# A change to a kernel

A Trainium2 kernel in raw Bass. Each change is traced through the code before it is run; then its result is given, and at the end why.

## The inputs

From the reference program:

~~~python
D_MODEL = 1024
BATCH = 1
SEQ = 128
DEPTH = 2
DEC_BATCH = 1
DEC_SEQ = 256
PAST_LEN = 128
GRID_W = 64
A_HEADS = 4
A_DH = 64
A_DV = 128
B_HEADS = 8
B_DH = 64
NA_ROWS = 8
NA_COLS = 16
C_HEADS = 4
C_DK = 64
C_DV = 128
RET_CHUNK = 128
N_BRANCH = 3
N_EXPERTS = 16
EXPERT_FF = 1024
EC_FACTOR = 2
ROPE_BASE = 10000.0
EPS = 1e-6
Q_BLOCK = 128
NEG_INF = -1e30
A_QK = A_HEADS * 2 * A_DH
A_V = A_HEADS * A_DV
B_W = B_HEADS * B_DH
C_QK = C_HEADS * C_DK
C_V = C_HEADS * C_DV
D_IN = 2 * A_QK + A_V + 3 * B_W + 2 * C_QK + 2 * C_V + N_BRANCH * D_MODEL
kernel_name = 'hybrid_diffusion_trunk_step'
~~~

The reference program's inputs, by name, type and shape:

~~~text
x_prompt: float32 [1, 128, 1024]
x_sample: float32 [1, 256, 1024]
cache_a_k: float32 [1, 2, 128, 4, 2, 64]
cache_a_v: float32 [1, 2, 128, 4, 128]
cache_b_k: float32 [1, 2, 128, 8, 64]
cache_b_v: float32 [1, 2, 128, 8, 64]
state_c_fwd: float32 [1, 2, 4, 64, 128]
state_c_bwd: float32 [1, 2, 4, 64, 128]
c: float32 [1, 1024]
c_ctx: float32 [1024]
w_mod: float32 [2, 1024, 6144]
b_mod: float32 [2, 6144]
norm_mix: float32 [2, 1024]
norm_ffn: float32 [2, 1024]
w_in: float32 [2, 1024, 7680]
diff_lambda: float32 [2, 4, 64]
diff_norm: float32 [2, 512]
na_rpb: float32 [2, 8, 15, 31]
ret_decay: float32 [2, 2, 4]
ret_norm: float32 [2, 512]
w_proj_a: float32 [2, 512, 1024]
w_proj_b: float32 [2, 512, 1024]
w_proj_c: float32 [2, 512, 1024]
w_out: float32 [2, 1024, 1024]
w_router: float32 [2, 1024, 16]
w_exp_gate: float32 [2, 16, 1024, 1024]
w_exp_up: float32 [2, 16, 1024, 1024]
w_exp_down: float32 [2, 16, 1024, 1024]
norm_final: float32 [1024]
~~~

## The kernel

This version passes the check below. Parts that the changes do not touch are left out, as marked.

~~~python
import math
from contextlib import ExitStack
import numpy as np
import concourse.bass as bass
from concourse import mybir
F32 = mybir.dt.float32
ALU = mybir.AluOpType
ACT = mybir.ActivationFunctionType
AX_X = mybir.AxisListType.X
P = 128
D = 1024
KD = D // P
NBLK = 3
T = NBLK * P
# ... lines 15 to 20 left out
HEADS_C = 4
# ... lines 22 to 26 left out
QUAD = 4
QUADS = NE // QUAD
SLOTS = 32
ROWS = CAP_LAT + CAP_CTX
# ... lines 31 to 33 left out
SLAB = 512
# ... lines 35 to 37 left out
CHAIN_MODS = 3
# ... lines 39 to 92 left out
    layer = np.zeros((DEPTH, 2), np.float32)
    for l in range(DEPTH):
        lam_init = 0.8 - 0.6 * math.exp(-0.3 * l)
        layer[l] = lam_init, 1.0 - lam_init
    return t, layer
def build(nc, x_in, cvec, cache_kT, cache_v, state_in_dram, w_mod, layer_vectors, layer_scalars,
# ... lines 99 to 103 left out
    with ctx:
# ... lines 105 to 108 left out
        dense = sb("dense", [P, DENSE])
        silu_c = sb("silu_c", [P, KD, 32])
        modT_all = sb("modT", [P, DEPTH, 48, 2])
# ... lines 112 to 116 left out
        square_mem = sb("square", [P, T + SLAB])
        square = square_mem[:, 0:2 * T].rearrange("p (u t) -> p u t", u=2)
# ... lines 119 to 141 left out
        decay_t = sb("decay_t", [P, 4, 8])
# ... lines 143 to 147 left out
        state0 = sb("state0", [P, 2, 2, P])
# ... lines 149 to 155 left out
        ones = c_("ones")
# ... lines 157 to 159 left out
        v_rows = dense[:, 24 * T:24 * T + 9 * SLAB].rearrange("p (m b e) -> p m b e", m=3, b=NBLK)
# ... lines 161 to 173 left out
        c_raw = a_free[:, 0:2 * T].rearrange("p (u t) -> p u t", u=2)
# ... lines 175 to 190 left out
        xgT = dense[:, 4096:4096 + KD * QUAD * ROWS + 16]
# ... lines 192 to 203 left out
        SUMS_Y = [dense[:, 4608:5632], decay_cols, dense[:, 10768:11792]]
        SUMS_Z = [dense[:, 9744:10768], dense[:, 11792:12816], dense[:, 12816:13840]]
        GATE_SUMS = {11: SUMS_X, 12: SUMS_Z, 13: SUMS_X, 14: SUMS_Z}
# ... lines 207 to 227 left out
        psum = ctx.enter_context(nc.psum_tensor("psum", [P, 8, SLAB], F32))
        Z = [0, 1]
        S = [2, 3]
        TR = [4, 7]
        O = [5, 6]
# ... lines 233 to 237 left out
        def sem(name, per_layer=0):
            s = ctx.enter_context(nc.semaphore(name))
            counts.append((s, per_layer))
            return s
        counts = []
        def from_layer(layer):
            def at(s, n):
                return layer * [k for other, k in counts if other is s][0] + n
# ... lines 246 to 253 left out
        chain_in = [sem(f"chain_in{i}") for i in range(CHAIN_MODS)]
# ... lines 255 to 265 left out
        z_read = sem("z_read")
# ... lines 267 to 272 left out
        state_in = sem("state_in", 16)
# ... lines 274 to 325 left out
        st_ev = sem("st_ev", 1)
        st1_ready = sem("st1_ready", 4)
        att_full = sem("att_full", 4)
# ... lines 329 to 336 stand in the diff
        crs_read = sem("crs_read", 4)
        c_done = sem("c_done", 4)
# ... lines 339 to 382 left out
        V, A_, G, M = nc.vector, nc.scalar, nc.gpsimd, nc.tensor
        def chain(eng, s):
            n = 0
            def then(ins):
                nonlocal n
                n += 1
                ins.then_inc(s, 1)
                eng.wait_ge(s, n)
# ... lines 391 to 412 left out
        def a_fill(l):
            m = DENSE_MODS[l]
            return [[("z", l, Z_FIRST + t)] for t in range(11)] + [
                [("mod", l, m[0]), ("mod", l, m[1])], [("modT", l, m[0]), ("mod", l, m[2])], [("modT", l, m[1]), ("modT", l, m[2])]]
        def b_fill(l):
            m = DENSE_MODS[l]
            steps = [[("norm", l, t), ("z", l, 22 + t)] for t in range(4)] + [[("z", l, 26)], [("z", l, 27)]]
            steps += [[("z", l, 28), ("mod", l, m[3]), ("mod", l, m[4])], [("z", l, 29)], [("z", l, 30)], [("modT", l, m[3]), ("mod", l, m[5])],
                      [("z", l, 31)], [("z", l, 32)]]
            if len(m) == 7:
                return steps + [[("modT", l, m[4]), ("mod", l, m[6])], [("modT", l, m[5]), ("modT", l, m[6])]]
            return steps + [[("modT", l, m[4])], [("modT", l, m[5])]]
        A_FILL = [a_fill(l) for l in range(DEPTH)]
        B_FILL = [b_fill(l) for l in range(DEPTH)]
        assert all(len(steps) == A_STEPS for steps in A_FILL)
        assert all(len(steps) == A_STEPS for steps in B_FILL)
        def chain_fill(l):
# ... lines 430 to 436 stand in the diff
                + [y for step in A_FILL[l] + B_FILL[l] for y in step] + CHAIN_FILL[l]]
        def f_of(kind, l, i):
            return FILL.index((kind, l, i))
        DENSE_FILLERS = [f_of("mod", l, 10) for l in range(DEPTH)]
        def filler_bank(f):
            if FILL[f] in (("z", 0, 2), ("z", 0, 3)):
                return O[FILL[f][2] - 2]
# ... lines 444 to 450 stand in the diff
        LAST_SUMS = {("branch", 4): 32, ("gate", 6): 36}
        MERGED_ORDER = [0, 2, 1, 3, 4, 6, 5, 7]
        def mod_rows(l, j):
# ... lines 454 to 460 stand in the diff
            return (square, tmp)[DENSE_MODS[l].index(j) % 2].rearrange("p u t -> p (u t)")[:, 0:SLAB]
        def mod_parts(j):
            return mod_columns[:, 32 * j:32 * j + 32]
        FIRST_SLABS = [[("mod", 0), ("mod", 2), ("mod", 1), ("w_in", 0), ("mod", 3)], [("mod", 1), ("mod", 3), ("w_in", 0)]]
        SLABS = [FIRST_SLABS[l] + [("w_in", j) for j in range(1, 6)] + [("mod", j) for j in DENSE_MODS[l][0:MODS_IN_A]]
                 + [("w_in", 6), ("w_in", 7), ("mod", DENSE_MODS[l][3]), ("mod", DENSE_MODS[l][4]), ("w_in", 8)] + [("mod", j) for j in DENSE_MODS[l][5:]]
# ... lines 467 to 471 left out
        def slab_source(l, n):
            kind, j = SLABS[l][n]
            w = [w_pa, w_pb, w_pc][j] if kind == "branch" else {"mod": w_mod, "w_in": w_in, "w_out": w_out}[kind]
# ... lines 475 to 525 left out
        def wait_slab_free(eng, l, n):
            at = from_layer(l)
            kind, j = SLABS[l][n]
            if kind == "mod":
                eng.wait_ge(z_full, f_of("mod", l, j) + 1)
            elif kind == "w_in" and j < 9:
                last_group = max(g for g, (slab, _, _) in enumerate(Z_GROUPS) if slab == j)
                eng.wait_ge(z_full, f_of("z", l, last_group) + 1)
# ... lines 534 to 543 left out
        with nc.Block() as block:
            @block.sync
            def _(sp):
# ... lines 547 to 565 left out
                for layer in range(DEPTH):
# ... lines 567 to 571 left out
                    def load_spare():
# ... lines 573 to 575 left out
                        sp.wait_ge(c_done, at(c_done, HEADS_C))
# ... lines 577 to 589 left out
                    def buffer_free(i):
                        if i < EARLY:
                            sp.wait_ge(c_done, at(c_done, HEADS_C))
# ... lines 593 to 608 left out
                    for n in range(after_first if layer == 0 else 0, len(SLABS[layer])):
# ... lines 610 to 619 left out
                        if n == after_first + 2:
                            sp.dma_start(vc_rows, cache_v[layer]).then_inc(values_in, 16)
                            sp.dma_start(w_r[:], w_router[layer]).then_inc(router_in, 16)
                            sp.dma_start(state0[:], state_in_dram[layer]).then_inc(state_in, 16)
# ... lines 624 to 655 left out
                    for i in [3, 4, 5] + list(range(EXPERT_BUFFERS, len(IN_PLACES))):
                        if i in CHAIN_AT[0:len(CHAIN[layer])]:
                            l, j = CHAIN[layer][CHAIN_AT.index(i)]
                            sp.wait_ge(z_full, f_of("mod", l, j) + 1)
# ... lines 660 to 675 left out
            def _(pool):
                link = chain(pool, pool_link)
                def add_squares(layer, mixer):
                    at = from_layer(layer)
                    pool.wait_ge(sq_ready, at(sq_ready, mixer * KD + 2))
                    G.tensor_tensor(sum_sq, squared[0], squared[1], ALU.add).then_inc(sq_added, 2)
                    for k in range(2, ADDED[layer, mixer]):
                        pool.wait_ge(sq_added, added_by(layer, mixer) + k)
                        pool.wait_ge(sq_ready, at(sq_ready, mixer * KD + k + 1))
                        G.tensor_tensor(sum_sq, sum_sq, squared[k % 4], ALU.add).then_inc(sq_added, 1)
                add_squares(0, 0)
                for layer in range(DEPTH):
# ... lines 688 to 693 left out
                    G.tensor_tensor(in_decay[:], in_decay[:], bwd_decay[:], ALU.add).then_inc(in_decay_ready, 1)
                    pool.wait_ge(bias_in, at(bias_in, 32))
                    for b in bias:
                        rows = b.rearrange("p h (r c) -> p (h r) c", c=GRID_W)
                        G.tensor_tensor(rows, rows, c_("window").unsqueeze(1).to_broadcast([P, 32, GRID_W]), ALU.add).then_inc(bias_ready, 1)
                    pool.wait_ge(cg_exp, at(cg_exp, 1))
                    G.tensor_scalar(cg_sig, cg_sig, 1.0, None, ALU.add).then_inc(cg_one, 1)
# ... lines 701 to 737 left out
                    pool.wait_ge(att_full, at(att_full, HEADS_C))
# ... lines 739 to 742 left out
                    pool.wait_ge(co_full, at(co_full, HEADS_C))
                    first_sums(lambda th, kh: z_quarter(1, th, kh), Z_SUMS[1])
                    last_sum(lambda th, kh: z_quarter(1, th, kh))
                    pool.wait_ge(att_ready, at(att_ready, HEADS_C))
                    pool.wait_ge(c_done, at(c_done, HEADS_C))
# ... lines 748 to 762 left out
                    G.memset(xgT[:, KD * QUAD * ROWS:KD * QUAD * ROWS + 16], 0.0).then_inc(rows_zero, 1)
# ... lines 764 to 769 left out
            def _(pe):
                def norm_part(bank, mixer, k, of_layer=None):
# ... lines 772 to 774 left out
                    M.matmul(psum[:, bank, 0:T], ones, squared[k % 4], start=k == added and k < KD - 1, stop=k == KD - 1).then_inc(sq_summed, 1)
# ... lines 776 to 788 left out
                for layer in range(DEPTH):
# ... lines 790 to 797 left out
                    def bank_free(f):
                        if f >= 2:
                            pe.wait_ge(z_read, f - 1)
                        return filler_bank(f)
                    def keep_busy(times):
                        for _ in range(times):
                            M.matmul(psum[:, S[0], 0:P], ident, ones, start=True, stop=True)
                    def mod_slab(l, j, halves=(0, 1)):
                        f = f_of("mod", l, j)
# ... lines 807 to 810 left out
                        else:
                            n = SLABS[l].index(("mod", j))
# ... lines 813 to 815 left out
                        for half in halves:
                            for q in range(4):
                                k = 4 * half + q
                                last = M.matmul(psum[32 * q:32 * q + 32, bank, :], silu_c[:, k, :], w[:, k, :],
                                                start=half == 0, stop=half == 1)
                        if halves[-1]:
# ... lines 822 to 828 stand in the diff
                    def z_first_half(g):
                        n = SLABS[layer].index(("w_in", 0))
                        if g == 0:
                            first_half_here(n)
                        for k in range(KD // 2):
                            if g == 0:
                                chunk_ready_wait(pe, layer, k)
                            M.matmul(psum[:, filler_bank(f_of("z", layer, g)), 0:T], ring[:, n % RING, k, g * P:(g + 1) * P], hT[:, k, :],
                                     start=k == 0, stop=False)
                    def z_group(l, g):
                        slab, j, kind = Z_GROUPS[g]
                        n = SLABS[l].index(("w_in", slab))
                        f = f_of("z", l, g)
# ... lines 842 to 856 left out
                    def a_norm(l, t):
                        f = f_of("norm", l, t)
                        pe.wait_ge(a_sq, at(a_sq, t + 1))
                        M.matmul(psum[:, bank_free(f), 0:T], ones, square[:, t % 2, :], start=True, stop=True).then_inc(z_full, 1)
                    def fill(step):
                        for kind, l, i in step:
                            {"mod": mod_slab, "modT": mod_transposed, "z": z_group, "norm": a_norm}[kind](l, i)
# ... lines 864 to 956 left out
                    def gate(m):
# ... lines 958 to 960 left out
                        if m == 0:
                            pe.wait_ge(z_read, DENSE_FILLERS[layer])
                        else:
                            pe.wait_ge(gate_exp, at(gate_exp, m))
                        for k in range(KD):
                            last = M.matmul(psum[:, Z[1], 0:T], ring[:, n_gate % RING, k, (m % 4) * P:(m % 4 + 1) * P], hT[:, k, :],
                                            start=k == 0, stop=k == KD - 1)
                        last.then_inc(gate_full, 1)
                    gate(0)
# ... lines 970 to 975 stand in the diff
                                            k_dec[:, kind, h * 64:(h + 1) * 64], v_rows[:, 2, b, h * P:(h + 1) * P], start=True, stop=True)
                        if kind % 2:
                            last.then_inc(st_full, 1)
                    def c_att(h):
# ... lines 980 to 983 left out
                        for b in range(NBLK):
                            blk = slice(b * P, (b + 1) * P)
                            last = M.matmul(psum[:, S[h % 2], blk], zT[part, CK + c, blk], zT[part, CQ + c, blk], start=True, stop=True)
                        last.then_inc(att_full, 1)
                    def c_out(h):
                        c, i = divmod(h, 2)
                        part = slice(64 * i, 64 * i + 64)
                        pe.wait_ge(att_ready, at(att_ready, h + 1))
# ... lines 992 to 997 stand in the diff
                        for b in range(NBLK):
                            out = psum[:, O[h % 2], b * P:(b + 1) * P]
                            last = M.matmul(out, v_rows[:, 2, b, h * P:(h + 1) * P], att[:, h % 2, b * P:(b + 1) * P], start=True, stop=b == 0)
                            if b:
                                for d in range(2):
# ... lines 1003 to 1015 stand in the diff
                            pe.wait_ge(crs, at(crs, h))
                        M.matmul(psum[:, TR[1], 0:T], ones, square[:, h % 2, :], start=True, stop=True).then_inc(cvar_full, 1)
                    n_proj = SLABS[layer].index(("branch", 0))
                    for m in range(KD):
                        if m < HEADS_C:
                            c_att(m)
# ... lines 1022 to 1030 stand in the diff
                        else:
                            gate(m)
                            pe.wait_ge(br_read, at(br_read, m))
                        w = slab_into(layer, n_proj)
                        for k in range(4):
                            last = M.matmul(psum[:, Z[0], 0:T], w[:, k, m * P:(m + 1) * P], zT[:, AQ + k, :], start=k == 0, stop=k == 3)
                        last.then_inc(br_full, 1)
                    def pair_product(kind, bank, side, weights, tokens):
                        cols = slice(side * TOKENS, (side + 1) * TOKENS)
                        chunks = tokens.shape[1]
                        for k in range(chunks):
                            last = M.matmul(psum[:, bank, cols], weights(k), tokens[:, k, :], start=k == 0, stop=k == chunks - 1)
# ... lines 1043 to 1047 left out
                    def pair(kind, u):
# ... lines 1049 to 1051 left out
                        if kind == "gate":
                            j = 11 + u // 2
                            quarter = lambda kh, nh: gate_weights(gate_quarter(layer, j, kh, nh), u)
                            sums = [gate_weights(in_chunks(x, 4), u) for x in GATE_SUMS[j]]
# ... lines 1056 to 1058 left out
                        else:
                            quarter = lambda kh, nh: branch_weights(branch_quarter(layer, branch, kh, nh), u)
                            sums = [branch_weights(x.rearrange("p (k h n) -> p k h n", k=2, h=2), u) for x in SUMS_Y]
# ... lines 1062 to 1064 left out
                            if u == 0:
                                pe.wait_ge(c_done, at(c_done, HEADS_C))
# ... lines 1067 to 1100 left out
                    for j in range(KD):
# ... lines 1102 to 1117 left out
                        if j == 1:
                            pe.wait_ge(router_in, at(router_in, 16))
                            pe.wait_ge(mod2_ready, at(mod2_ready, 1))
                            pe.wait_ge(co_read, at(co_read, 4))
# ... lines 1122 to 1152 left out
                    M.matmul(psum[CTX_ROWS, TR[1], 0:P], aff[:, 0, :], ident, start=True, stop=True)
                    for b in range(1, NBLK):
                        last = transpose(psum[LAT_ROWS, TR[1], (b - 1) * P:b * P], aff[:, b, :])
                    last.then_inc(affT_full, 1)
                    pe.wait_ge(z_read, f_of(*CHAIN_FILL[layer][0]) + 1)
# ... lines 1158 to 1160 left out
                    fill(CHAIN_FILL[layer][1:EARLY_CHAIN[layer]])
# ... lines 1162 to 1164 left out
                    M.matmul(psum[:, TR[1], 0:NE], place[CTX_ROWS, 0:P], ident[CTX_ROWS, CTX_ROWS], start=True, stop=True, is_transpose=True)
                    for b in range(1, NBLK):
# ... lines 1167 to 1173 stand in the diff
                        pe.wait_ge(pick_ready, at(pick_ready, quad + 1))
                        if quad == 0:
                            pe.wait_ge(z_read, f_of(*CHAIN_FILL[layer][EARLY_CHAIN[layer] - 1]) + 1)
# ... lines 1177 to 1180 left out
                        for half in range(2):
                            chunks = range(4 * half, 4 * half + 4)
                            for k in chunks:
                                for b in (1, 2):
                                    last = M.matmul(psum[:, XG[half], (k % 4) * P:(k % 4 + 1) * P], x_rows[:, b, k * P:(k + 1) * P],
                                                    pick[:, b].rearrange("p e s -> p (e s)"), start=b == 1, stop=b == 2)
                            last.then_inc(xg_full, 1)
                            for k in chunks:
                                last = M.matmul(psum[:, XG[2 + half], (k % 4) * HALF:(k % 4 + 1) * HALF], x_rows[:, 0, k * P:(k + 1) * P],
# ... lines 1190 to 1224 left out
                    def up_product(expert):
                        if expert >= 1:
                            pe.wait_ge(hid_ready, at(hid_ready, expert))
                        else:
                            pe.wait_ge(z_read, ALL_FILLERS[layer])
# ... lines 1230 to 1264 left out
                    def scatter(quad):
# ... lines 1266 to 1271 left out
                        for n in range(KD):
# ... lines 1273 to 1276 left out
                                pe.wait_ge(sc_read, at(sc_read, KD * quad + n - 3))
                            cols = slice((n % 4) * P, (n % 4 + 1) * P)
# ... lines 1279 to 1284 stand in the diff
                        quad, nth = divmod(e, QUAD)
                        if e + 1 < NE:
                            gate_product(e + 1)
# ... lines 1288 to 1301 left out
                norm_sum(TR[0], 0, DEPTH)
            @block.scalar
            def _(sc):
                link = chain(sc, act_link)
                def squares(layer, mixer):
                    at = from_layer(layer)
                    first = mixer * KD
                    for k in range(KD):
# ... lines 1310 to 1317 left out
                        A_.activation(squared[k % 4], xT[:, k, :], ACT.Square).then_inc(sq_ready, 1)
# ... lines 1319 to 1324 left out
                for layer in range(DEPTH):
                    at = from_layer(layer)
                    modT, scale_mix, scale_ffn = modT_all[:, layer], scale_mix_all[:, layer], scale_ffn_all[:, layer]
# ... lines 1328 to 1339 left out
                    def read_mod(l, j):
# ... lines 1341 to 1346 left out
                        A_.activation(mod_rows(l, j), psum[:, filler_bank(f), :], ACT.Copy).then_inc(z_read, 1)
                    def read_modT(l, j):
                        f = f_of("modT", l, j)
                        sc.wait_ge(z_full, f + 1)
                        A_.activation(mod_parts(j).rearrange("p (c q g) -> p c q g", c=4, q=4),
                                      psum[:, filler_bank(f), :].rearrange("p (c q w) -> p c q w", c=4, q=4)[:, :, :, 0:2],
                                      ACT.Copy).then_inc(z_read, 1)
                    def read_z(l, g):
# ... lines 1355 to 1357 left out
                        if kind == "rows":
                            mixer = {2: 0, 5: 1, 7: 2}[slab]
                            A_.activation(v_rows[:, mixer, j, :], psum[:, filler_bank(f), :], ACT.Copy).then_inc(z_read, 1)
                        else:
                            chunk = {0: AQ, 1: AK, 3: BQ, 4: BK, 6: CQ, 8: CG}[slab] + j
                            s = SCALE if chunk in (CK, CK + 1) else 1.0
                            A_.activation(zT[:, chunk, :], psum[:, filler_bank(f), 0:T], ACT.Copy, scale=s).then_inc(z_read, 1)
                    def read_norm(l, t):
# ... lines 1366 to 1369 left out
                        A_.activation(tmp[:, t % 2, :], psum[:, Z[f % 2], 0:T], ACT.Ln, scale=1.0 / P, bias=c_("eps")).then_inc(z_read, 1)
                        sc.wait_ge(z_read, f + 1)
                        A_.activation(tmp[:, t % 2, :], tmp[:, t % 2, :], ACT.Exp, scale=-0.5).then_inc(nrs, 1)
                    def read(step):
                        for kind, l, i in step:
                            {"mod": read_mod, "modT": read_modT, "z": read_z, "norm": read_norm}[kind](l, i)
# ... lines 1376 to 1389 left out
                    def decay_logs():
# ... lines 1391 to 1394 left out
                        A_.activation(decay_t[:, 2], decay_t[:, 1], ACT.Ln, bias=c_("one")).then_inc(ln_ready, 1)
# ... lines 1396 to 1422 left out
                    sc.wait_ge(z_read, f_of("z", layer, 10) + 1)
                    sc.dma_start(new_av[layer], v_rows[:, 0, 0, :]).then_inc(v_stored, 16)
# ... lines 1425 to 1439 left out
                    def read_pT(n):
# ... lines 1441 to 1444 left out
                        A_.activation(probsT[:, n % 2, 0, 0:keys], psum[:, TR[0], 0:keys], ACT.Copy).then_inc(pT_act, 1)
                    def read_o(n):
                        mixer, u = divmod(n, UNITS)
                        if u % NBLK == NBLK - 1:
                            c = u // NBLK
                            sc.wait_ge(o_full, at(o_full, n + 1))
                            A_.activation(zT[:, (AQ, BQ)[mixer] + c, :], psum[:, O[c % 2], 0:T], ACT.Copy).then_inc(o_read, 1)
                    for t in range(A_STEPS):
# ... lines 1453 to 1459 left out
                        if t == 10:
                            sc.wait_ge(z_read, f_of("z", layer, 21) + 1)
                            sc.dma_start(new_bv[layer], v_rows[:, 1, 0, :]).then_inc(v_stored, 16)
                    for t in range(A_STEPS):
                        if t < 4:
                            sc.wait_ge(o_read, at(o_read, t + 1))
                            A_.activation(square[:, t % 2, :], zT[:, AQ + t, :], ACT.Square).then_inc(a_sq, 1)
# ... lines 1467 to 1472 left out
                        read(B_FILL[layer][t])
                    sc.wait_ge(z_read, f_of("z", layer, 18) + 1)
# ... lines 1475 to 1477 left out
                    sc.wait_ge(z_read, f_of("z", layer, 32) + 1)
                    A_.activation(cg_sig, zT[:, CG:CG + 4, :].rearrange("p c t -> p (c t)"), ACT.Exp, scale=-1.0).then_inc(cg_exp, 1)
                    sc.wait_ge(st_full, at(st_full, 1))
                    A_.activation(ctx_state.rearrange("p d c e -> p (d c e)"), psum[:, TR[0], :], ACT.Copy).then_inc(st_ev, 1)
                    sc.wait_ge(st_ev, at(st_ev, 1))
                    for d, out in enumerate((new_sf, new_sb)):
                        sc.dma_start(out[layer].rearrange("(c i) k e -> (i k) c e", c=2), ctx_state[:, d]).then_inc(stored, 16)
# ... lines 1485 to 1494 stand in the diff
                            A_.activation(c_rs[:, h % 2, :], psum[:, TR[1], 0:T], ACT.Ln, scale=1.0 / P, bias=c_("eps")).then_inc(crs, 1)
                            sc.wait_ge(crs, at(crs, h + 1))
                            A_.activation(c_rs[:, h % 2, :], c_rs[:, h % 2, :], ACT.Exp, scale=-0.5).then_inc(crs_read, 1)
# ... lines 1498 to 1503 stand in the diff
                        sc.wait_ge(gate_full, at(gate_full, m + 1))
                        if m >= 2:
# ... lines 1506 to 1522 left out
                    inverse_rms(TR[0], 2)
                    read(CHAIN_FILL[layer][0:1])
# ... lines 1525 to 1527 left out
                    A_.activation(rs_columns, psum[:, TR[0], 0:6], ACT.Copy).then_inc(rs_col_read, 1)
# ... lines 1529 to 1533 left out
                                      scale=rs_columns[:, 2 * b:2 * b + 1]).then_inc(hr_ev, 1)
                    for n in range(2 * NBLK):
                        read_x(n)
# ... lines 1537 to 1543 stand in the diff
                            for q in range(4):
                                k = 4 * part + q
                                last = A_.activation(xgT_by_slot[:, QUAD * k:QUAD * (k + 1), 0:CAP_LAT],
                                                     psum[:, XG[part], q * P:(q + 1) * P].rearrange("p (e s) -> p e s", s=CAP_LAT), ACT.Identity,
                                                     bias=modT[:, 24 + k, 1:2], scale=scale_ffn[:, k, 1:2])
                            last.then_inc(xg_act, 1)
                    def silu(expert):
                        sc.wait_ge(gate_h, at(gate_h, 2 * expert + 2))
                        if expert >= 1:
# ... lines 1553 to 1558 stand in the diff
                        if e + 1 < NE:
                            silu(e + 1)
                        if e + 2 == NE:
                            sc.wait_ge(silu_ready, at(silu_ready, NE))
                            A_.preload_act_table_set("natural_log_exp_and_others")
                        if e + 1 < NE:
                            sc.wait_ge(ht_full, at(ht_full, e + 1))
                            A_.activation(hidT.rearrange("p q h s -> p (q h s)"), psum[:, TR[0], :], ACT.Copy).then_inc(ht_read, 1)
                        if e + 2 == NE:
                            sc.wait_ge(ht_full, at(ht_full, NE))
                            A_.activation(act, psum[:, TR[0], :], ACT.Copy).then_inc(ht_read, 1)
# ... lines 1570 to 1574 left out
                        for half in range(2):
                            last = A_.activation(out_lat[half][SLOTS * nth:SLOTS * (nth + 1)], psum[HALF * half:HALF * half + CAP_LAT, TR[1], :], ACT.Copy)
# ... lines 1577 to 1591 left out
            def _(dve):
                then = chain(dve, dve_link)
                def finish_mods(l, first, last):
                    dve.wait_ge(vec_in, 16)
                    dve.wait_ge(z_read, f_of("modT", l, last) + 1)
# ... lines 1597 to 1613 left out
                for layer in range(DEPTH):
                    at = from_layer(layer)
                    modT, scale_mix, scale_ffn, vecT = modT_all[:, layer], scale_mix_all[:, layer], scale_ffn_all[:, layer], vecT_all[:, layer]
# ... lines 1617 to 1638 left out
                    def decays():
# ... lines 1640 to 1644 left out
                        V.reduce_sum(lamb[:, 0:2], prod, axis=AX_X).then_inc(lam_sum, 1)
                        then(V.tensor_scalar(decay_t[:, 3], decay, -1.0, None, ALU.mult))
                        V.tensor_tensor(decay_t[:, 0], decay, decay_t[:, 3], ALU.max).then_inc(abs_ready, 1)
# ... lines 1648 to 1653 left out
                        V.tensor_tensor(decay, decay_t[:, 3], decay_t[:, 2], ALU.subtract).then_inc(decay_ready, 1)
                        dve.wait_ge(decay_ready, at(decay_ready, 1))
                    for c in range(8):
                        if c == 2:
                            decays()
                        dve.wait_ge(z_read, f_of("z", layer, c) + 1)
# ... lines 1660 to 1666 left out
                        V.tensor_tensor(zT[:, ROTATED[c], LAT], zT[:, ROTATED[c], LAT], tmp[:, c % 2, 0:2 * P], ALU.add).then_inc(rope_done, 1)
                    def row_max(n):
# ... lines 1669 to 1676 left out
                        else:
# ... lines 1678 to 1680 left out
                            for i in range(2):
                                h = 2 * c + i
                                V.scalar_tensor_tensor(out=probs[:, n % 2, i, 0:2 * P], in0=psum[:, S[i], 0:2 * P], scalar=SCALE,
                                                       in1=bias[b - 1][:, h, :], op0=ALU.mult, op1=ALU.add)
                                then(V.tensor_scalar(probs[:, n % 2, i, 2 * P:T], psum[:, S[i], 2 * P:T], SCALE, None, ALU.mult))
                            then(V.reduce_max(small[:, n % 2, 4:6], probs[:, n % 2, :, :], axis=AX_X))
                            V.tensor_scalar(small[:, n % 2, 0:2], small[:, n % 2, 4:6], -1.0, None, ALU.mult).then_inc(s_max, 1)
                    def normalise(n):
# ... lines 1689 to 1691 left out
                        then(V.reciprocal(small[:, n % 2, 4:6], small[:, n % 2, 2:4]))
                        p0, p1 = probs[:, n % 2, 0, 0:keys], probs[:, n % 2, 1, 0:keys]
                        if mixer == 0:
                            then(V.tensor_tensor(small[:, n % 2, 6:7], small[:, n % 2, 5:6], lamb[:, 5:6], ALU.mult))
                            then(V.tensor_scalar(p1, p1, small[:, n % 2, 6:7], None, ALU.mult))
                            V.scalar_tensor_tensor(out=p0, in0=p0, scalar=small[:, n % 2, 4:5], in1=p1, op0=ALU.mult, op1=ALU.add).then_inc(p_ready, 1)
                        else:
                            V.tensor_scalar(p0, p0, small[:, n % 2, 4:5], None, ALU.mult)
                            V.tensor_scalar(p1, p1, small[:, n % 2, 5:6], None, ALU.mult).then_inc(p_ready, 1)
# ... lines 1701 to 1707 stand in the diff
                        if 1 <= t <= UNITS:
                            n = UNITS + t - 1
# ... lines 1710 to 1712 left out
                            V.tensor_copy(probsT[:, n % 2, 1, 0:keys], psum[:, TR[1], 0:keys]).then_inc(pT_dve, 1)
# ... lines 1714 to 1721 left out
                    for kind, (b, d) in enumerate(((0, 0), (0, 1), (1, 0), (2, 1))):
                        rows = psum[:, S[b // 2], (b % 2) * 2 * P:(b % 2 + 1) * 2 * P].rearrange("p (h e) -> p h e", h=4)
                        V.tensor_tensor(k_dec[:, kind, :].rearrange("p (h e) -> p h e", h=4), rows,
                                        k_decay[:, d, :].unsqueeze(2).to_broadcast(heads), ALU.mult).then_inc(kr_ev, 1)
                    for d in range(2):
                        for c in range(2):
                            V.tensor_tensor(q_dec[:, d, c, :].rearrange("p (b t) -> p b t", b=2),
                                            zT[:, CQ + c, LAT].rearrange("p (b t) -> p b t", b=2),
                                            q_decay[:, d, c, :].unsqueeze(1).to_broadcast([P, 2, P]), ALU.mult).then_inc(qd_ready, 1)
                    dve.wait_ge(in_decay_ready, at(in_decay_ready, 1))
                    dve.wait_ge(st_full, at(st_full, 2))
                    dve.wait_ge(state_in, at(state_in, 16))
                    for d in range(2):
                        for c in range(2):
# ... lines 1736 to 1741 stand in the diff
                    for m in range(KD):
                        if m < HEADS_C:
# ... lines 1744 to 1747 left out
                            V.tensor_tensor(att[:, m % 2, :].rearrange("p (b t) -> p b t", b=NBLK),
                                            psum[:, S[m % 2], 0:T].rearrange("p (b t) -> p b t", b=NBLK),
                                            in_decay[:, m, :].unsqueeze(1).to_broadcast(blocks), ALU.mult).then_inc(att_ready, 1)
                        if m < HEADS_C:
                            cg, sig = zT[:, CG + m, :], cg_sig[:, m * T:(m + 1) * T]
                            dve.wait_ge(cg_one, at(cg_one, 1))
                            then(V.reciprocal(sig, sig))
# ... lines 1755 to 1765 stand in the diff
                                                   in1=zT[:, CG + h, :], op0=ALU.mult, op1=ALU.mult).then_inc(c_done, 1)
                        g = gate_e[m % 2]
                        dve.wait_ge(gate_exp, at(gate_exp, m + 1))
                        then(V.tensor_scalar(g, g, 1.0, None, ALU.add))
                        then(V.reciprocal(g, g))
                        dve.wait_ge(br_full, at(br_full, m + 1))
                        V.tensor_tensor(merged[:, m, :], g, psum[:, Z[0], 0:T], ALU.mult).then_inc(br_read, 1)
                    def pair_sums(kind, u, out):
# ... lines 1774 to 1782 left out
                        V.tensor_tensor(outer, halves(b), pair_first[kind].unsqueeze(1).to_broadcast(two), ALU.add).then_inc(summed, 1)
                        dve.wait_ge(full, at(full, 7 * u + 5))
                        dve.wait_ge(summed, at(summed, 4 * u + 1))
                        V.tensor_tensor(inner, halves(c), corner.unsqueeze(1).to_broadcast(two), ALU.add).then_inc(summed, 1)
                        dve.wait_ge(summed, at(summed, 4 * u + 2))
                        V.tensor_tensor(corner, psum[:, c, TOKENS:T], blocks[:, 1, :], ALU.add).then_inc(summed, 1)
                        dve.wait_ge(full, at(full, 7 * u + 7))
                        dve.wait_ge(summed, at(summed, 4 * u + 3))
                        V.tensor_tensor(inner, halves(d), inner, ALU.add).then_inc(summed, 1)
                    def gated_pair(u):
# ... lines 1793 to 1797 left out
                        V.tensor_tensor(pair, pair, pair_branch.rearrange("p (s t) -> p s t", s=2), ALU.add).then_inc(br_read, 2)
# ... lines 1799 to 1804 left out
                    for g in range(2):
                        V.tensor_tensor(router_scaled[:, g], w_r[:], scale_ffn[:, :, g].unsqueeze(2).to_broadcast([P, KD, 32]), ALU.mult).then_inc(router_ready, 1)
                    for j in range(KD):
                        if j == 4:
                            dve.wait_ge(shift_full, at(shift_full, 1))
                            V.tensor_copy(shift_logits, psum[:, O[0], 0:2]).then_inc(shift_read, 1)
# ... lines 1811 to 1825 left out
                    V.tensor_tensor(tmp[:, 1, CTX], psum[:, O[0], CTX], rs[:, CTX], ALU.mult).then_inc(lgT_read, 1)
                    V.tensor_tensor(tmp[:, 1, LAT], psum[:, TR[1], LAT], rs[:, LAT], ALU.mult).then_inc(lgT_read, 1)
# ... lines 1828 to 1832 left out
                    V.tensor_tensor(aff, logits, per_block[:, 0:3].unsqueeze(2).to_broadcast(wide), ALU.subtract).then_inc(lg_max, 1)
# ... lines 1834 to 1836 left out
                    V.tensor_tensor(aff, aff, per_block[:, 8:11].unsqueeze(2).to_broadcast(wide), ALU.mult).then_inc(aff_ready, 1)
# ... lines 1838 to 1849 left out
                    V.tensor_copy(slot_of[:, 0], psum[:, TR[1], 0:NE]).then_inc(slots_ev, 1)
                    V.tensor_copy(slot_of[:, 1:NBLK], psum[:, TR[0], NE:NBLK * NE].rearrange("p (b e) -> p b e", b=NBLK - 1)).then_inc(slots_ev, 1)
                    dve.wait_ge(slots_ev, at(slots_ev, 2))
                    dve.wait_ge(rows_zero, at(rows_zero, 1))
                    def choose(quad):
# ... lines 1855 to 1859 left out
                        V.tensor_tensor(pick, c_("slot").unsqueeze(1).unsqueeze(1).to_broadcast(shape),
                                        slot_of[:, :, experts].unsqueeze(3).to_broadcast(shape), ALU.is_equal).then_inc(pick_ready, 1)
                        dve.wait_ge(pick_ready, at(pick_ready, quad + 1))
                        V.tensor_tensor(pick_g, pick, aff[:, :, experts].unsqueeze(3).to_broadcast(shape), ALU.mult).then_inc(pick_g_ready, 1)
# ... lines 1864 to 1888 left out
                    for e in range(NE):
# ... lines 1890 to 1892 left out
                        if e == 1:
                            dve.wait_ge(z_read, ALL_FILLERS[layer])
# ... lines 1895 to 1927 left out
                for n in range(KD // 2):
# ... lines 1929 to 1931 left out
                    V.tensor_tensor(pair, pair, rs[:].unsqueeze(1).to_broadcast([P, 2, T]), ALU.mult).then_inc(y_ready, 1)
# ... lines 1933 to 2013 left out
~~~

## The check

Each version is built for the chip and then run in the instruction-level simulator with its race detector on. The run must end, and the outputs must be finite and agree with the reference within bounds. A version can fail by a data race, a semaphore race, a deadlock, NaN or inf, wrong values, a read of memory that it has not written, or a refusal by the build. The simulator fills memory that was never written with NaN and refuses most reads of bytes that still belong to an earlier tile.

## Change 1, to the kernel above

~~~diff
--- before.py
+++ after.py
@@ -329,8 +329,7 @@
         att_ready = sem("att_ready", 4)
         co_full = sem("co_full", 4)
         co_read = sem("co_read", 4)
-        cmean_full = sem("cmean_full", 4)
-        ccen = sem("ccen", 4)
+        centered = sem("centered", 4)
         csq = sem("csq", 4)
         cvar_full = sem("cvar_full", 4)
         crs = sem("crs", 4)
@@ -430,7 +429,7 @@
             m = CHAIN[l]
             steps = [("mod",) + m[0], ("mod",) + m[1], ("modT",) + m[0]]
             if len(m) == CHAIN_MODS:
-                return steps + [("mod",) + m[2], ("modT",) + m[1], ("modT",) + m[2]]
+                return steps[0:2] + [("mod",) + m[2], ("modT",) + m[0], ("modT",) + m[1], ("modT",) + m[2]]
             return steps + [("modT",) + m[1]]
         CHAIN_FILL = [chain_fill(l) for l in range(DEPTH)]
         FILL = [x for l in range(DEPTH) for x in START_FILL[l] + [("z", l, g) for g in range(Z_FIRST)]
@@ -444,7 +443,7 @@
             if FILL[f] in CHAIN_FILL[0][EARLY_CHAIN[0]:]:
                 return S[1]
             return (S if FILL[f] in START_FILL[0] + START_FILL[1] else Z)[f % 2]
-        EARLY_CHAIN = [5, 4]
+        EARLY_CHAIN = [4, 4]
         ALL_FILLERS = [f_of(*CHAIN_FILL[l][-1]) + 1 for l in range(DEPTH)]
         SECOND_SUMS = {("gate", 0): 7, ("gate", 2): 20, ("gate", 4): 28, ("branch", 4): 30, ("gate", 6): 34}
         THIRD_SUMS = {("gate", 0): 16, ("branch", 4): 31, ("gate", 6): 35}
@@ -454,7 +453,7 @@
             chain = CHAIN[0] + CHAIN[1]
             if (l, j) in chain:
                 u = [m.index((l, j)) for m in CHAIN if (l, j) in m][0]
-                return xgT[:, u * SLAB:(u + 1) * SLAB]
+                return act if u == CHAIN_MODS - 1 else xgT[:, u * SLAB:(u + 1) * SLAB]
             if j in START_MODS[l]:
                 u = START_MODS[l].index(j) % 2
                 return probsT.rearrange("p a b t -> p (a b t)")[:, u * SLAB:(u + 1) * SLAB]
@@ -822,7 +821,8 @@
                             last.then_inc(z_full, 1)
                     def mod_transposed(l, j):
                         f = f_of("modT", l, j)
-                        pe.wait_ge(z_read, max(f_of("mod", l, j) + 1, f - 1))
+                        same_bank = filler_bank(f) == filler_bank(f - 1)
+                        pe.wait_ge(z_read, max(f_of("mod", l, j) + 1, f if same_bank else f - 1))
                         for c in range(4):
                             last = transpose(psum[:, filler_bank(f), c * P:(c + 1) * P], mod_rows(l, j)[:, c * P:(c + 1) * P])
                         last.then_inc(z_full, 1)
@@ -970,6 +970,8 @@
                     pe.wait_ge(pT_dve, at(pT_dve, UNITS))
                     pe.wait_ge(kr_ev, at(kr_ev, 4))
                     for kind, b in ((0, 0), (1, 0), (2, 1), (3, 2)):
+                        if kind == 2:
+                            pe.wait_ge(centered, at(centered, 3))
                         for h in range(HEADS_C):
                             c, i = divmod(h, 2)
                             last = M.matmul(psum[64 * i:64 * i + 64, TR[kind // 2], (kind % 2) * 2 * P + c * P:(kind % 2) * 2 * P + (c + 1) * P],
@@ -992,6 +994,7 @@
                         if h == 0:
                             pe.wait_ge(st1_ready, at(st1_ready, 4))
                             pe.wait_ge(qd_ready, at(qd_ready, 4))
+                            pe.wait_ge(centered, at(centered, 4))
                             pe.wait_ge(o_read, at(o_read, 8))
                         if h >= 2:
                             pe.wait_ge(co_read, at(co_read, h - 1))
@@ -1003,13 +1006,6 @@
                                     state = state0 if (b == 1) == (d == 0) else state1
                                     last = M.matmul(out, state[part, d, c, :], q_dec[part, d, c, (b - 1) * P:b * P], start=False, stop=d == 1)
                         last.then_inc(co_full, 1)
-                    def c_mean(h):
-                        if h == 0:
-                            pe.wait_ge(st_ev, at(st_ev, 1))
-                        pe.wait_ge(co_read, at(co_read, h + 1))
-                        if h >= 1:
-                            pe.wait_ge(ccen, at(ccen, h))
-                        M.matmul(psum[:, TR[0], 0:T], ones, c_raw[:, h % 2, :], start=True, stop=True).then_inc(cmean_full, 1)
                     def c_var(h):
                         pe.wait_ge(csq, at(csq, h + 1))
                         if h >= 1:
@@ -1022,9 +1018,7 @@
                         if 1 <= m <= HEADS_C:
                             c_out(m - 1)
                         if 2 <= m <= HEADS_C + 1:
-                            c_mean(m - 2)
-                        if 3 <= m <= HEADS_C + 2:
-                            c_var(m - 3)
+                            c_var(m - 2)
                         if m == 0:
                             slab_here(n_proj)
                             pe.wait_ge(a_done, at(a_done, 4))
@@ -1167,7 +1161,7 @@
                         last = transpose(psum[:, TR[0], b * NE:(b + 1) * NE], place[LAT_ROWS, (b - 1) * P:b * P])
                     last.then_inc(slots_tr, 1)
                     if layer == 0:
-                        fill(CHAIN_FILL[layer][EARLY_CHAIN[layer]:])
+                        fill(CHAIN_FILL[layer][EARLY_CHAIN[layer]:EARLY_CHAIN[layer] + 1])
                     else:
                         keep_busy(3)
                     def gather(quad):
@@ -1279,6 +1273,7 @@
                             M.matmul(psum[:, SC[n % 4], CTX], out_ctx[n // 4][:, cols], pick_gT[:, CTX], start=True, stop=True)
                             M.matmul(psum[:, SC[n % 4], LAT], out_lat[n // 4][:, cols], pick_gT[:, LAT], start=True, stop=True).then_inc(sc_full, 1)
                     gather(0)
+                    fill(CHAIN_FILL[layer][EARLY_CHAIN[layer] + 1:])
                     gate_product(0)
                     up_product(0)
                     for e in range(NE):
@@ -1485,10 +1480,6 @@
                     for m in range(KD):
                         if 2 <= m <= HEADS_C + 1:
                             h = m - 2
-                            sc.wait_ge(ccen, at(ccen, h + 1))
-                            A_.activation(square[:, h % 2, :], c_raw[:, h % 2, :], ACT.Square).then_inc(csq, 1)
-                        if 3 <= m <= HEADS_C + 2:
-                            h = m - 3
                             sc.wait_ge(cvar_full, at(cvar_full, h + 1))
                             if h >= 2:
                                 sc.wait_ge(c_done, at(c_done, h - 1))
@@ -1498,6 +1489,9 @@
                         if 1 <= m <= HEADS_C:
                             h = m - 1
                             sc.wait_ge(co_full, at(co_full, h + 1))
+                            if h >= 2:
+                                sc.wait_ge(cvar_full, at(cvar_full, h - 1))
+                            A_.activation(square[:, h % 2, :], psum[:, O[h % 2], 0:T], ACT.Square).then_inc(csq, 1)
                             if h >= 2:
                                 sc.wait_ge(c_done, at(c_done, h - 1))
                             A_.activation(c_raw[:, h % 2, :], psum[:, O[h % 2], 0:T], ACT.Copy).then_inc(co_read, 1)
@@ -1537,7 +1531,7 @@
                     read(CHAIN_FILL[layer][1:EARLY_CHAIN[layer]])
                     sc.wait_ge(stored, at(stored, 32))
                     A_.preload_act_table(ACT.Silu)
-                    read(CHAIN_FILL[layer][EARLY_CHAIN[layer]:])
+                    read(CHAIN_FILL[layer][EARLY_CHAIN[layer]:EARLY_CHAIN[layer] + 1])
                     def read_gathered(quad):
                         for part in range(2):
                             sc.wait_ge(xg_full, at(xg_full, 4 * quad + 2 * part + 1))
@@ -1553,6 +1547,7 @@
                             sc.wait_ge(hid_ready, at(hid_ready, expert))
                         A_.activation(act, psum[:, S[0], :], ACT.Silu).then_inc(silu_ready, 1)
                     read_gathered(0)
+                    read(CHAIN_FILL[layer][EARLY_CHAIN[layer] + 1:])
                     silu(0)
                     for e in range(NE):
                         quad, nth = divmod(e, QUAD)
@@ -1701,7 +1696,20 @@
                     for n in range(UNITS):
                         row_max(n)
                         normalise(n)
+                    def center(n, x):
+                        sums = decay_t[:].rearrange("p a h -> p (a h)")[:, 4 * n:4 * n + 4]
+                        then(V.reduce_sum(sums, x, axis=AX_X))
+                        V.scalar_tensor_tensor(out=x, in0=sums.unsqueeze(2).to_broadcast([P, 4, P]), scalar=-1.0 / P, in1=x,
+                                               op0=ALU.mult, op1=ALU.add).then_inc(centered, 1)
+                    def value_heads(b):
+                        return v_rows[:, 2, b, :].rearrange("p (h e) -> p h e", h=HEADS_C)
                     for t in range(A_STEPS):
+                        if t == 8:
+                            dve.wait_ge(state_in, at(state_in, 16))
+                            center(3, state0[:].rearrange("p d c e -> p (d c) e"))
+                        if t in (9, 10):
+                            dve.wait_ge(z_read, f_of("z", layer, 18 + t) + 1)
+                            center(t - 8, value_heads(t - 8))
                         if t < UNITS:
                             row_max(UNITS + t)
                             normalise(UNITS + t)
@@ -1736,6 +1744,7 @@
                             V.scalar_tensor_tensor(out=state1[:, d, c, :], in0=state0[:, d, c, :], scalar=chunk_decay[:, d, c:c + 1],
                                                    in1=psum[:, TR[1], d * 2 * P + c * P:d * 2 * P + (c + 1) * P],
                                                    op0=ALU.mult, op1=ALU.add).then_inc(st1_ready, 1)
+                    center(0, value_heads(0))
                     finish_mods(layer, 4, 9)
                     finish_scale(layer, scale_ffn_all, slice(32, 40), slice(56, 64)).then_inc(mod2_ready, 1)
                     dve.wait_ge(mod2_ready, at(mod2_ready, 1))
@@ -1755,11 +1764,6 @@
                             then(V.tensor_tensor(cg, cg, sig, ALU.mult))
                         if 2 <= m <= HEADS_C + 1:
                             h = m - 2
-                            dve.wait_ge(cmean_full, at(cmean_full, h + 1))
-                            V.scalar_tensor_tensor(out=c_raw[:, h % 2, :], in0=psum[:, TR[0], 0:T], scalar=-1.0 / P, in1=c_raw[:, h % 2, :],
-                                                   op0=ALU.mult, op1=ALU.add).then_inc(ccen, 1)
-                        if 3 <= m <= HEADS_C + 2:
-                            h = m - 3
                             dve.wait_ge(crs_read, at(crs_read, h + 1))
                             then(V.tensor_tensor(c_rs[:, h % 2, :], c_rs[:, h % 2, :], c_raw[:, h % 2, :], ALU.mult))
                             V.scalar_tensor_tensor(out=zT[:, CG + h, :], in0=c_rs[:, h % 2, :], scalar=vecT[:, 68 + h:69 + h],
~~~

### Trace

1. Hunks in order:
   - Semaphores: `cmean_full` and `ccen` go; `centered` (4 per layer) arrives.
   - `chain_fill`, three-mod case: becomes mod0, mod1, mod2, modT0, modT1, modT2.
   - `EARLY_CHAIN` goes from [5, 4] to [4, 4].
   - `mod_rows`: the third chain mod goes to `act`.
   - `mod_transposed`: waits for `f` instead of `f - 1` when the bank repeats.
   - PE states: wait on `centered` 3 before kind 2.
   - `c_out(0)`: waits on `centered` 4.
   - `c_mean` goes; `c_var` runs one trip earlier.
   - Late fill is split around `gather(0)`, on PE and ScalarE.
   - ScalarE: Square now reads bank O; Ln/Exp run one trip earlier.
   - VectorE: `center` on `state0` and `v_rows[:, 2, b]`, sums kept in `decay_t`; the `ccen` step goes; the final product runs one trip earlier.

2. Algebra. Is the output still centred over its 128 rows? `c_out` sums `v_rows[:, 2, b, head]` times `att`, plus `state0`/`state1` times `q_dec`, and the output partition is e. With every v row and state row at zero mean over e, the result has zero mean. `state1` is `state0*decay` plus the kind 2/3 product, which uses blocks 1 and 2, both centred. The stored `ctx_state` must stay uncentred: it comes from kinds 0 and 1 on block 0 and bank TR[0]. `center(0, ...)` sits after `dve.wait_ge(st_full, at(st_full, 2))`, so those matmuls have finished. The DMAs `new_av` and `new_bv` use mixers 0 and 1, not 2. The values agree.

3. Which z groups feed blocks 1 and 2? With slabs of 4,4,3,4,4,3,4,3,4 groups, rows of mixer 2 are groups 26, 27, 28; the stores' waits on 10 and 21 fit this count. At t=9 the wait is on 27 for `center(1)`; at t=10 it is on 28 for `center(2)`. Block 0 (26) is covered by these, since `z_read` counts in ScalarE order. `center(3)` follows `state_in` 16.

4. Same-engine read after write. `reduce_sum` into `sums` goes through `then`, which waits. The `state1` product reads `state0`, written by `center(3)`, and VectorE never waits on `centered` itself. However `st_full` 2 is raised by PE after `pe.wait_ge(centered, at(centered, 3))`, so the wait on `st_full` carries it. The three earlier increments are state0, b1 and b2; the fourth is b0, and `c_out(0)` waits for 4. Layer 1 adds 4, which equals the declared count.

5. Scratch. `decay_t` flattened is 32 wide; n=0..3 uses columns 0..15, rows 0 and 1. The printed readers of those rows are in the abs/Exp/Ln chain, finished before `decay_ready`. Rows 2 and 3 are untouched. In layer 1 ScalarE rewrites row 1 only after `abs_ready`, a VectorE event behind many link waits. Uses of rows 0 and 1 in left-out lines are not visible.

6. Operands. `reduce_sum` takes [P,4,128] to [P,4], the form of the `reduce_max` on `small`. The second op has two SBUF inputs starting at partition 0, fp32, in place with equal pattern, and scalar immediate. Two SBUF inputs in the same quadrant avoid the hang that the Trainium skill describes under "VectorE: DVE Perf Modes".

7. Deadlock of the early waits? VectorE at t=9 and 10 needs `B_FILL` steps 5 and 6, read by ScalarE at its trips 5 and 6, whose attention inputs VectorE gave at earlier trips. `state0` is loaded at slab `after_first + 2`, early. PE waits for `centered` 3 after `pT_dve` UNITS, later than t=10. No cycle.

8. Retention pipeline by hand.
   - m=1: PE `c_out(0)`; ScalarE waits `co_full` 1, Square into square[0] (`csq` 1), Copy into c_raw[0] (`co_read` 1).
   - m=2: PE `c_out(1)`, then `c_var(0)` on `csq` 1; ScalarE waits `cvar_full` 1, Ln, Exp (`crs_read` 1), then handles head 1. VectorE gives `c_done` 1.
   - m=3: PE `c_out(2)` needs `co_read` 1. `c_var(1)` needs `csq` 2 and `crs` 1. ScalarE's Square of head 2 waits `cvar_full` 1, so the PE read of square[0] is over; the Copy waits `c_done` 1, given by VectorE at m=2.
   - m=5: `c_var(3)` on `csq` 4, given at ScalarE m=4; Ln of head 3 waits `c_done` 2, given at VectorE m=3.

   No ring closes. Each `gate(m)` comes after these in PE order and ScalarE reaches `gate_full` afterwards.

9. Does `co_read` cover the Square's read of bank O? It sits on the Copy, a later ScalarE instruction, and the PSUM page of the Trainium skill calls ScalarE's queue strict FIFO, which speaks of order. For head h+2, `c_out` waits on the Copy's completion; that Copy reads the same bank after the Square, and for h>=2 the wait on `c_done` stands between. Later `csq` is waited on too. Completion of the two in order matches `last.then_inc(xg_act, 1)` over four activations. The remaining doubt is small.

10. What did `c_mean` carry? It waited on `st_ev` before overwriting TR[0]. Now the next writer of TR[0] comes after PE waits such as `csq`, which ScalarE raises after `sc.wait_ge(st_ev, ...)`. TR[1] under `c_var(0)` was freed by `st1_ready` 4 in `c_out(0)`. The square memory at m=1 was last held by dense mod rows, transposed before their `modT` reads on the same ScalarE. `c_rs` is written one trip earlier and its placement is left out.

11. Chain in layer 0. Early steps are mod0, mod1, mod2, modT0, in alternating Z banks. `bank_free` for mod2 waits `z_read` for f-2. modT1 and modT2 both fall in `CHAIN_FILL[0][4:]`, bank S[1]. modT1 follows a Z bank, so it waits f-1; S[1] was already free at this point for the older modT2. modT2 has `same_bank` true and waits `z_read >= f`, modT1 read. `gather(0)` waits only for modT0, so does it touch S[1]? XG is left out. The former code let modT2 pend in S[1] across the same gather, whose wait covered only the early chain, and `up_product(0)` waits `ALL_FILLERS`.

12. Row memory. mod0 and mod1 rows lie in `xgT[:, 0:1024]`, which gathered data overwrite. ScalarE reads modT1 before `read_gathered(0)`, and VectorE's part follows `xg_full`, raised by PE after modT1. modT2 reads `act`, 512 wide; `silu(0)` overwrites it only after `read` of modT2 waits `z_full`. ScalarE order (modT1, gathered, modT2, silu) matches PE order (modT1, gather, modT2, gate), so no deadlock. Whether `act` shares bytes with router data live at the early chain is left out.

13. Layer 1: its chain has four steps if two mods, so both late slices are empty and the early wait names the last step as before. Three mods would exceed the waits, but the old `EARLY_CHAIN` of 4 and the layer-0-only late fill imply two.

14. Weighing: no fault follows from the printed lines. The riskiest new access is `center(0)` in place on `v_rows[:, 2, 0]`, closed by `st_full` 2 ahead and `centered` 4 in `c_out(0)`. Left over are the unseen placements of `act` and `c_rs`; if one overlaps live data, a data race would be met first. The forecast is a pass.

Verdict before the run: it passes the check (chance of passing: 80 in 100).

### Result

The version passed the check. It also gave the right result on a Trainium2 chip.

## Why change 1 passed

A near version failed with a data race:

~~~text
RaceCondition: Single-core race (core 0)
WRITE(dense) without proper synchronization with prior op READ(dense) which is PE instruction #1335, but this WRITE is only synchronized with PE instructions through #1330.
Prior Instruction I-2710 :  PE Matmult wait:S[z_read]>=64 out=[dt.float32@psum_set+1536:[[4096, 128], [1, 128]]] in=[dt.float32@const_set:[[1918, 128], [1, 128]], dt.float32@dense_set+5120:[[13840, 128], [1, 128]]] start_tensor_calc=True stop_tensor_calc=True is_transpose=True tile_size=(128, 128) tile_position=(0, 0) 
[cut]
~~~

From that version to this one:

~~~diff
--- before.py
+++ after.py
@@ -454,5 +454,5 @@
             if (l, j) in chain:
                 u = [m.index((l, j)) for m in CHAIN if (l, j) in m][0]
-                return xgT[:, u * SLAB:(u + 1) * SLAB]
+                return act if u == CHAIN_MODS - 1 else xgT[:, u * SLAB:(u + 1) * SLAB]
             if j in START_MODS[l]:
                 u = START_MODS[l].index(j) % 2
~~~

The riskiest place is the third chain mod. Its transpose now runs in `fill(CHAIN_FILL[layer][EARLY_CHAIN[layer] + 1:])`, after `gather(0)`. On ScalarE, `read_gathered(0)` comes before the matching `read(...)`. The gathered rows are written into `xgT` on `xg_full`, which PE raises inside `gather(0)`, before that transpose. No wait therefore holds those writes back for it.

What keeps it right is `return act if u == CHAIN_MODS - 1 else xgT[:, u * SLAB:(u + 1) * SLAB]`. `act` is next overwritten by `silu(0)`, and ScalarE reaches that only after the third transpose has been read. Mods 0 and 1 stay in `xgT`, but both are transposed before the gather.

The near version kept mod 2 in `xgT`. With `xgT` starting at `dense` 4096, u = 2 starts at 4096 + 2·512 = 5120, and the message names a transpose reading `dense_set+5120` into `psum_set+1536`, which is 3·512, bank `S[1]`. That is the first block of the third mod. The message does not name the writing instruction; a gathered-row write is likely. That this access pair must be synchronized comes from the message. The same result on the chip is reported for this version only.

The trace in hindsight. The forecast was right. Step 12 decided it: mod 2 is read from `act`, and `silu(0)` comes after its read. It did not say that `xgT` would have raced for this mod, but its order of events shows it. Step 9 has one false word: "Later `csq` is waited on too". `c_var(h)` waits for `csq` h + 1 at trip h + 2, before `c_out(h + 2)` at trip h + 3, so the Square's read of bank O is ordered before the overwrite and the "remaining doubt" closes in code. Steps 5, 10, 11 and 12 rested on left-out lines for `decay_t` readers and the places of `c_rs`, `XG` and `act`; the checker's pass settles these for the checker's run.

To carry over. When a read is moved behind a phase that refills its buffer, as the third transpose behind `gather(0)`, check which semaphore releases the refill and whether it is raised before the moved read; if so, the data must lie elsewhere until that read ends, or the refill must also wait for that read.
